# A change to a kernel

A Trainium2 kernel in Tile for eight cores. Each change is traced through the code before it is run; then its result is given, and at the end why.

## The inputs

From the reference program:

~~~python
D_MODEL = 1024
BATCH = 1
SEQ = 2048
DEPTH = 1
HEAD_DIM = 64
N_MIXERS = 4
GROUP_WIDTH = D_MODEL // N_MIXERS
N_GROUP_HEADS = GROUP_WIDTH // HEAD_DIM
MIX_WIDTH = N_MIXERS * GROUP_WIDTH
N_IN_SLICES = 13
IN_WIDTH = N_IN_SLICES * GROUP_WIDTH
DILATED_PAIRS = ((128, 1), (512, 4), (2048, 16))
ATT_BLOCK = 128
SGU_CHUNK = 128
POOL_SIZES = (2, 4, 8, 16)
POOL_CH = GROUP_WIDTH // len(POOL_SIZES)
RET_CHUNK = 128
NORM_EPS = 1e-6
kernel_name = "hymba_hybrid_dilated_sgu_pool_retention"
_drawn_inputs = setup_float32
def setup_float32(seed: int = 0) -> dict:
    key = jax.random.key(0)
    ks = jax.random.split(key, 12)
    f32 = jnp.float32
    nrm = lambda k, shape: jax.random.normal(k, shape, f32)
    return {
        "x": nrm(ks[0], (BATCH, SEQ, D_MODEL)),
        "pre_g": 1.0 + 0.05 * nrm(ks[1], (DEPTH, D_MODEL)),
        "w_in": nrm(ks[2], (DEPTH, D_MODEL, IN_WIDTH)) * D_MODEL ** -0.5,
        "sgu_g": 1.0 + 0.05 * nrm(ks[3], (DEPTH, GROUP_WIDTH)),
        "sgu_w": nrm(ks[4], (DEPTH, N_GROUP_HEADS, SGU_CHUNK, SGU_CHUNK)) * SGU_CHUNK ** -0.5,
        "sgu_b": 1.0 + 0.05 * nrm(ks[5], (DEPTH, N_GROUP_HEADS, SGU_CHUNK)),
        "pool_w": nrm(ks[6], (DEPTH, len(POOL_SIZES), POOL_CH, POOL_CH)) * POOL_CH ** -0.5,
        "pool_scale": 1.0 + 0.1 * nrm(ks[7], (DEPTH, GROUP_WIDTH)),
        "ret_g": 1.0 + 0.05 * nrm(ks[8], (DEPTH, GROUP_WIDTH)),
        "w_out": nrm(ks[9], (DEPTH, MIX_WIDTH, D_MODEL)) * MIX_WIDTH ** -0.5,
        "post_g": 1.0 + 0.05 * nrm(ks[10], (DEPTH, D_MODEL)),
    }
def setup_float32(seed=0):
    import zlib
    import numpy as np
    out = dict(_drawn_inputs(seed))
    spreads = {}
    factors = {}
    for name, (base, spread) in spreads.items():
        noise = np.random.default_rng([zlib.crc32(name.encode()), seed]).standard_normal(out[name].shape)
        drawn = base * np.exp(spread * noise) if base else spread * noise
        out[name] = __import__('jax').numpy.asarray(drawn.astype(out[name].dtype))
    for name, factor in factors.items():
        out[name] = (out[name] * factor).astype(out[name].dtype)
    return out
def setup_inputs():
    return {k: jnp.asarray(v).astype(jnp.bfloat16) for k, v in setup_float32(0).items()}
~~~

## The kernel

This version passes the check below. Parts that the changes do not touch are left out, as marked.

~~~python
from contextlib import ExitStack
import ml_dtypes
import numpy as np
import concourse.bass as bass
import concourse.tile as tile
from concourse import mybir
from concourse.masks import make_identity
from concourse.libnrt import PhysicalAddress, get_dma_mask_from_physical, logical_to_physical_core_id
ALL8 = ("core_a", "core_b", "hbm")
BF = mybir.dt.bfloat16
F32 = mybir.dt.float32
AF = mybir.ActivationFunctionType
OP = mybir.AluOpType
NEG = -1e30
EPS = 1e-6
SL = {n: i for i, n in enumerate(
    ("aq", "ak", "av", "ag", "bu", "bv", "bg", "cx", "cg", "dq", "dk", "dv", "dg"))}
def input_shard_spec():
    return {"x": (None, ALL8, None)}
def _common():
    p = np.arange(128)[:, None]
    f = np.arange(128)[None, :]
# ... lines 23 to 55 left out
def _percore():
    blocks, aug = [], []
    off = {}
    for c in range(8):
# ... lines 60 to 64 left out
        for w in (2, 4, 8, 16):
            cnt = np.minimum(f + 1, w) if c == 0 else np.full_like(f, w)
            bm.append(((f >= p) & (f - p < w)) / cnt - (f == p))
        cols["bm0"] = np.concatenate(bm, 1)
# ... lines 69 to 89 left out
        for k, v in cols.items():
            off[k] = (o, v.shape[1])
            o += v.shape[1]
        blocks.append(np.concatenate(list(cols.values()), 1))
        slope = 2.0 ** (-2.0 * (hh + 1))
        u = np.arange(1024)
        own = 2 * u + b
        t = np.concatenate([own, 2 * u + 1 - b])
        a = np.ones((5, 3072))
        a[0, 0:1024] = 0.0
        a[1, 0:1024] = slope
        a[2, 0:1024] = slope
        a[3, 0:1024] = -slope * (own // 128 * 128)
        a[4, 0:1024] = -slope * (own % 128)
        a[1, 1024:] = t // 128 * 128
        a[2, 1024:] = t % 128
        aug.append(a)
    return (np.stack(blocks).astype(ml_dtypes.bfloat16), off,
            np.stack(aug).astype(ml_dtypes.bfloat16))
def kernel(tc: tile.TileContext, ins: dict, outs: list) -> None:
# ... lines 110 to 117 left out
    with ExitStack() as es:
        sb = es.enter_context(tc.sbuf_pool(name="sb", bufs=1))
# ... lines 120 to 123 left out
        T = {}
        def mm(*args, **kw):
            T["mm"] = tc.keep_in_program_order(nc.tensor.matmul(*args, **kw)).ins
        def inorder(ins):
            tc.keep_in_program_order(ins)
        def tr(*args):
            tc.keep_in_program_order(nc.tensor.transpose(*args))
        def bank():
            return pmm.tile([128, 512], F32, tag="mm", name="mm")
        def sbank():
            return pss.tile([128, 512], F32, tag="s", name="s")
        idt = sb.tile([128, 128], BF, name="idt")
        make_identity(nc, idt[:])
        ident = idt[:]
        pid = nc.gpsimd.partition_id()
        warm = sb.tile([128, 1], F32, name="warm")
        nc.vector.memset(warm[:], 0.0)
        nc.scalar.activation(out=warm[:], in_=warm[:], func=AF.Exp)
        wz = sb.tile([128, 512], BF, name="wz")
        nc.vector.memset(wz[:], 0.0)
        wps = sbank()
        def warm_up(n):
            for _ in range(n):
                mm(wps[:], lhsT=wz[:, 0:128], rhs=wz[:], start=True, stop=True)
        warm_up(5)
        def load(after=False, **kw):
            d = tc.keep_in_program_order(nc.sync.dma_start(**kw))
            if after:
                tc.add_manual_dep(d.ins, T["mm"].name, mybir.DependencyInfo(
                    mybir.DependencyClass.Sync, mybir.DependencyReason.DATA), reason="load after")
        xt = sb.tile([128, 2, 1024], BF, name="xt")
        vec8 = sb.tile([8, 128], BF, name="vec8")
        vec4 = sb.tile([4, 128], BF, name="vec4")
# ... lines 157 to 160 left out
        W = {}
        wbuf = [sb.tile([128, 8, 256], BF, name=f"w{i}") for i in range(9)]
        def load_w(n, i, after=False):
            W[n] = wbuf[i]
            load(after=after, out=W[n][:],
                 in_=ins["w_in"][0, :, SL[n] * 256:(SL[n] + 1) * 256].rearrange("(k p) c -> p k c", p=128))
        for i, n in enumerate(("aq", "ak", "av", "dk")):
            load_w(n, i)
        pt = sb.tile([128, ptab.shape[2]], BF, name="pt")
        qx = sb.tile([128, 1024], BF, name="qx")
        kx = sb.tile([128, 2, 1024], BF, name="kx")
        at = atab_d[bass.ds(pid, 1), :, :].rearrange("o p f -> (o p) f")
        nc.gpsimd.dma_start(out=qx[64:69, :], in_=at[:, 0:1024])
        nc.gpsimd.dma_start(out=kx[64:69, :, :], in_=at[:, 1024:3072].rearrange("p (o u) -> p o u", o=2))
        nc.gpsimd.dma_start(out=pt[:], in_=ptab_d[bass.ds(pid, 1), :, :].rearrange("o p f -> (o p) f"))
        ct = sb.tile([128, ctab.shape[1]], BF, name="ct")
        c1 = coff["zeta"][0] + coff["zeta"][1]
        load(out=ct[:, 0:c1], in_=ctab_d[:, 0:c1])
        sguw = sb.tile([128, 4, 128], BF, name="sguw")
        sgug = sb.tile([128, 256], BF, name="sgug")
        sgb = sb.tile([128, 2, 128], BF, name="sgb")
        plw = sb.tile([128, 2, 128], BF, name="plw")
        wo = [sb.tile([128, 2, 1024], BF, name=f"wo{k}") for k in range(4)]
        nc.vector.memset(plw[:], 0.0)
        def small_loads():
            load(out=vec4[0:2, :], in_=ins["pool_scale"][0, :].rearrange("(k p) -> k p", p=128))
            load(out=vec4[2:4, :], in_=ins["ret_g"][0, :].rearrange("(k p) -> k p", p=128))
            load(out=sguw[:], in_=ins["sgu_w"][0].rearrange("g t s -> t g s"))
            load(out=sgug[:], in_=ins["sgu_g"][0, :].partition_broadcast(128))
            for g in range(4):
                q = (g % 2) * 64
                load(out=sgb[q:q + 64, g // 2, :], in_=ins["sgu_b"][0, g, :].partition_broadcast(64))
                load(out=plw[q:q + 64, g // 2, q:q + 64], in_=ins["pool_w"][0, g])
        x64 = sb.tile([128, 2, 512], BF, name="x64")
        postg2 = sb.tile([128, 512], BF, name="postg2")
        x32 = sb.tile([128, 4, 256], BF, name="x32")
        postg4 = sb.tile([128, 256], BF, name="postg4")
        def load_ends():
            for c2 in range(2):
                p, cs = slice(64 * c2, 64 * c2 + 64), slice(512 * c2, 512 * c2 + 512)
                load(after=True, out=postg2[p, :], in_=ins["post_g"][0, cs].partition_broadcast(64))
                load(out=x64[p, :, :], in_=xin[0, 0:128, cs].rearrange("(i p) d -> p i d", p=64))
        def load_quarters():
            for c4 in range(4):
                p, cs = slice(32 * c4, 32 * c4 + 32), slice(256 * c4, 256 * c4 + 256)
                load(after=True, out=postg4[p, :], in_=ins["post_g"][0, cs].partition_broadcast(32))
                load(out=x32[p, :, :], in_=xin[0, 128:256, cs].rearrange("(i p) d -> p i d", p=32))
        def load_wo(k):
            load(after=True, out=wo[k][:],
                 in_=ins["w_out"][0, k * 256:(k + 1) * 256, :].rearrange("(k p) c -> p k c", p=128))
        def C(k):
            o, w = coff[k]
            return ct[:, o:o + w]
        def Pc(k):
            o, w = poff[k]
            return pt[:, o:o + w]
        def rstd_of(dst, ms, n):
            return nc.gpsimd.tensor_tensor(out=dst, in0=ms, in1=mhalf[:, 0:n], op=OP.pow)
        epsc = sb.tile([128, 1], F32, name="epsc")
        nc.vector.memset(epsc[:], EPS)
        mhalf = sb.tile([128, 8], F32, name="mhalf")
        nc.vector.memset(mhalf[:], -0.5)
        one1 = sb.tile([128, 1], BF, name="one1")
        nc.vector.memset(one1[:], 1.0 / 64)
        ss = sb.tile([128, 2, 2], F32, name="ss")
        ms = sb.tile([128, 2], F32, name="ms")
        rs = sb.tile([128, 2], F32, name="rs")
        rhl = sb.tile([128, 2, 2], BF, name="rhl")
        RB = sb.tile([128, 256], F32, name="RB")
        xg = sb.tile([128, 8, 256], BF, name="xg")
        xT = sb.tile([128, 8, 256], BF, name="xT")
        vec = sb.tile([128, 12], F32, name="vec")
        def squares(t):
            ja = rot.tile([128, 512], BF, tag="pT", name="jk")
            tc.keep_in_program_order(
                nc.scalar.activation(out=ja[:], in_=xt[:, t, 0:512], func=AF.Square, scale=1.0 / 32,
                                     accum_out=ss[:, t, 0:1]))
            jd = rot.tile([128, 512], BF, tag="pg", name="pg")
            tc.keep_in_program_order(
                nc.vector.tensor_tensor_reduce(out=jd[:], in0=xt[:, t, 512:1024], in1=xt[:, t, 512:1024],
                                               scale=1.0 / 1024, scalar=EPS, op0=OP.mult, op1=OP.add,
                                               accum_out=ss[:, t, 1:2]))
        def transposes(t):
            tps = []
            for pool, tag, k0, k1 in ((pmm, "mm", 0, 5), (pss, "s", 5, 8)):
                tp = pool.tile([128, 1024], BF, tag=tag, name="tp")
                for k in range(k0, k1):
                    tr(tp[:, (k - k0) * 128:(k - k0 + 1) * 128], xt[:, t, k * 128:(k + 1) * 128], ident)
                tps.append(tp)
            return tps
        def scale_x(t, tps):
            tc.keep_in_program_order(
                nc.vector.tensor_tensor(out=xg[:, 0:5, t * 128:(t + 1) * 128],
                                        in0=tps[0][:, 0:640].rearrange("p (k f) -> p k f", k=5),
                                        in1=vec[:, 0:5].unsqueeze(2).to_broadcast([128, 5, 128]), op=OP.mult))
            for k in range(5, 8):
                tc.keep_in_program_order(
                    nc.scalar.activation(out=xg[:, k, t * 128:(t + 1) * 128],
                                         in_=tps[1][:, (k - 5) * 128:(k - 4) * 128],
                                         func=AF.Copy, scale=vec[:, k:k + 1]))
        squares(0)
        vps = pmm.tile([128, 1024], BF, tag="mm", name="vps")
# ... lines 263 to 274 left out
        vaug = sb.tile([128, 46, 128], BF, name="vaug")
        sq = sb.tile([64, 8, 128], BF, name="sq")
        sk = sb.tile([64, 8, 2, 128], BF, name="sk")
        sv = sb.tile([128, 8, 128], BF, name="sv")
        def rms_row():
            ps = sbank()
            for t in range(2):
                for i in range(2):
                    mm(ps[:, t * 128:(t + 1) * 128], lhsT=rhl[:, i, t:t + 1].to_broadcast([128, 128]), rhs=ident,
                       start=i == 0, stop=i == 1)
            nc.scalar.activation(out=RB[:], in_=ps[:, 0:256], func=AF.Copy)
        def lay_out(n, emit):
            banks = []
            for c2, ps in enumerate((bank(), sbank())):
                for k in range(8):
                    mm(ps[:, 0:256], lhsT=W[n][:, k, c2 * 128:(c2 + 1) * 128], rhs=xg[:, k, :],
                       start=k == 0, stop=k == 7)
                banks.append(ps)
            if n == "aq":
                rms_row()
            for c2, ps in enumerate(banks):
                emit(c2, [[x[64 * hp:64 * hp + 64, 0:256].rearrange("p (u b) -> p b u", b=2) for x in (ps, RB)]
                          for hp in range(2)])
        def emit_q(c2, srcs):
            for hp, (src, rb) in enumerate(srcs):
                h = 2 * c2 + hp
                nc.vector.scalar_tensor_tensor(out=sq[:, 2 * h:2 * h + 2, :], in0=src, scalar=0.125, in1=rb,
                                               op0=OP.mult, op1=OP.mult)
        def emit_k(c2, srcs):
            for hp, (src, rb) in enumerate(srcs):
                nc.vector.tensor_tensor(out=sk[:, 2 * (2 * c2 + hp), :, :], in0=src, in1=rb, op=OP.mult)
            d = sk[:, 4 * c2:4 * c2 + 4, :, :].rearrange("p (h b) o u -> p h b o u", h=2)
            for o in range(2):
                nc.scalar.activation(out=d[:, :, 1, o, :], in_=d[:, :, 0, 1 - o, :], func=AF.Copy)
        def emit_v(c2, srcs):
            for hp, (src, rb) in enumerate(srcs):
                h = 2 * c2 + hp
                nc.vector.tensor_tensor(out=sv[0:64, 2 * h:2 * h + 2, :], in0=src, in1=rb, op=OP.mult)
            d = sv[:, 4 * c2:4 * c2 + 4, :].rearrange("p (h b) u -> p h b u", h=2)
            for b in range(2):
                nc.scalar.activation(out=d[64:128, :, b, :], in_=d[0:64, :, 1 - b, :], func=AF.Copy)
        rv = sb.tile([128, 1024], BF, name="rv")
        lay_out("aq", emit_q)
        rbx = RB[:].unsqueeze(1)
        def norm_x(e, k0, k1):
            tc.keep_in_program_order(e.tensor_tensor(out=xT[:, k0:k1, :], in0=xg[:, k0:k1, :],
                                                     in1=rbx.to_broadcast([128, k1 - k0, 256]), op=OP.mult))
        norm_x(nc.gpsimd, 0, 2)
        norm_x(nc.gpsimd, 2, 4)
        lay_out("ak", emit_k)
        norm_x(nc.vector, 4, 6)
# ... lines 326 to 330 left out
        with tc.collective(replica_groups=groups, shared_outs=[qx[0:64, :], kx[0:64, :, :], rv[:]], sems=3) as cc:
# ... lines 332 to 337 left out
            for i, d in enumerate((qx[0:64, :], kx[0:64, :, :], rv[:])):
                cc.wait_inc(cc.sems[i], incs[i], acquire=[d], expected_ns=1500)
        tc.keep_in_program_order(nc.gpsimd.memset(vaug[:, :, 64:128], 1.0))
        def tile_of(name, shape, dt=BF):
            T[name] = sb.tile(shape, dt, name=name)
            return T[name]
        yT = tile_of("yT", [128, 8, 256])
        def proj_ch(n):
            ps = bank()
            for c2 in range(2):
                for k in range(8):
                    mm(ps[:, c2 * 256:(c2 + 1) * 256], lhsT=W[n][:, k, c2 * 128:(c2 + 1) * 128],
                       rhs=xT[:, k, :], start=k == 0, stop=k == 7)
                    yield 131
            T["ps"] = ps
        def proj_tok(n):
            ps = bank()
            for t in range(2):
                for k in range(8):
                    mm(ps[:, t * 256:(t + 1) * 256], lhsT=xT[:, k, t * 128:(t + 1) * 128],
                       rhs=W[n][:, k, :], start=k == 0, stop=k == 7)
                    yield 131
            T["ps"] = ps
        def q64(t):
            return slice(64 * t, 64 * t + 64)
        GATES = {"bg": ("bm", 2), "cg": ("pyT", 4), "dg": ("onT", 6), "ag": (None, 0)}
        def gate(n, t):
            ps = sbank() if n == "ag" else bank()
            for c2 in range(2):
                for k in range(8):
# ... lines 368 to 371 left out
            if n != "ag":
                sil = rot.tile([128, 2, 64], BF, tag=f"s{n}", name=f"s{n}")
# ... lines 374 to 379 left out
            sil = rot.tile([64, 2, 128], BF, tag="sag", name="sag")
# ... lines 381 to 388 left out
        def copy_of(n, name, proj):
            yield from proj(n)
            dst = tile_of(name, [128, 2, 256])[:].rearrange("p a b -> p (a b)")
            if n == "dq":
                inorder(nc.vector.tensor_copy(out=dst, in_=T["ps"][:]))
            else:
                nc.scalar.activation(out=dst, in_=T["ps"][:], func=AF.Copy)
        def dk_tok():
            tp = pmm.tile([128, 1024], BF, tag="mm", name="tp")
            for t in range(2):
                for c2 in range(2):
                    tr(tp[:, t * 256 + c2 * 128:t * 256 + c2 * 128 + 128], T["dkT"][:, c2, t * 128:(t + 1) * 128], ident)
                    yield 66
            nc.vector.tensor_tensor(out=tile_of("dkz", [128, 2, 256])[:],
                                    in0=tp[:, 0:512].rearrange("p (t c) -> p t c", t=2),
                                    in1=C("zeta").unsqueeze(1).to_broadcast([128, 2, 256]), op=OP.mult)
        def states():
# ... lines 406 to 415 left out
            Ssend = sb.tile([64, 256], BF, name="Ssend")
# ... lines 417 to 429 left out
        def scale_states():
            Sall, Sc = T["Sall"], tile_of("Sc", [128, 4, 256])
            for i in range(2):
                inorder(nc.gpsimd.tensor_tensor(
                    out=Sc[64 * i:64 * i + 64].rearrange("p r (h e) -> p (r h) e", h=4),
                    in0=Sall[:, 4 * i:4 * i + 4, :].rearrange("p r (h e) -> p (r h) e", h=4),
                    in1=Pc("coef")[0:64, 16 * i:16 * i + 16].unsqueeze(2).to_broadcast([64, 16, 64]), op=OP.mult))
        def inner():
            dqx = tile_of("dqx", [128, 2, 256])
            inorder(nc.gpsimd.tensor_tensor(
                out=dqx[:].rearrange("p c (t i) -> p c t i", t=2),
                in0=T["dqT"][:].rearrange("p c (t i) -> p c t i", t=2),
# ... lines 442 to 456 left out
        def bv_part():
            yield from proj_tok("bv")
            ps = T["ps"]
            bvn = sb.tile([128, 2, 256], BF, name="bvn")
            st6 = sb.tile([128, 2, 6], F32, name="st6")
            mv = sb.tile([128, 2, 2], F32, name="mv")
            vare = sb.tile([128, 2], F32, name="vare")
            brs = sb.tile([128, 2], F32, name="brs")
# ... lines 465 to 469 left out
            for t in range(2):
                nc.vector.tensor_scalar(out=bvn[:, t, :], in0=ps[:, t * 256:(t + 1) * 256], scalar1=mv[:, t, 0:1],
                                        scalar2=brs[:, t:t + 1], op0=OP.subtract, op1=OP.mult)
            nc.gpsimd.tensor_tensor(out=tile_of("bvg", [128, 2, 256])[:], in0=bvn[:],
                                    in1=sgug[:].unsqueeze(1).to_broadcast([128, 2, 256]), op=OP.mult)
        def sgu_w():
            tp = pmm.tile([128, 1024], BF, tag="mm", name="tp")
            for g in range(4):
                tr(tp[:, g * 128:(g + 1) * 128], sguw[:, g, :], ident)
                yield 66
            nc.vector.tensor_tensor(out=tile_of("swT", [128, 4, 128])[:],
                                    in0=tp[:, 0:512].rearrange("p (g t) -> p g t", g=4),
                                    in1=C("triu").unsqueeze(1).to_broadcast([128, 4, 128]), op=OP.mult)
# ... lines 483 to 496 left out
        def pooling():
            pl, cx, halo = bank(), T["cx"], T["halo"]
            for t, gp, halo_part, gq in [(t, gp, hp, gq) for t in range(2) for gp in range(2)
                                         for hp in range(2) for gq in range(2)]:
                g, q, o = 2 * gp + gq, gq * 64, gp * 256 + t * 128
                cs = slice(g * 64, (g + 1) * 64)
                if not halo_part:
                    main = (Pc("bm0") if t == 0 else C("bm"))[:, g * 128:(g + 1) * 128]
                    mm(pl[q:q + 64, o:o + 128], lhsT=cx[:, t, cs], rhs=main, start=True, stop=False)
                else:
                    prevt, tab = (halo[:, cs], Pc("bh")) if t == 0 else (cx[:, 0, cs], C("boff"))
                    mm(pl[q:q + 64, o:o + 16], lhsT=prevt, rhs=tab[:, g * 16:(g + 1) * 16], start=False, stop=True)
            yield 800
            nc.scalar.activation(out=tile_of("plT", [128, 512])[:], in_=pl[:], func=AF.Copy)
        def pool_out():
            py = bank()
            for c2 in range(2):
                mm(py[:, c2 * 256:(c2 + 1) * 256], lhsT=plw[:, c2, :], rhs=T["plT"][:, c2 * 256:(c2 + 1) * 256],
                   start=True, stop=True)
                yield 131
            pyT = tile_of("pyT", [128, 2, 256])
            for c2 in range(2):
                nc.scalar.activation(out=pyT[:, c2, :], in_=py[:, c2 * 256:(c2 + 1) * 256], func=AF.Copy,
                                     scale=vec[:, 8 + c2:9 + c2])
        quart = sb.tile([128, 128], F32, name="quart")
        def cross_state():
            nc.gpsimd.tensor_copy(out=quart[:], in_=C("quart"))
            prevp = bank()
            for r in range(4):
# ... lines 526 to 534 left out
        def retain():
            ofs = [bank(), bank()]
            def of_ap(t, h):
                o = t * 128 + (h // 2) * 64
                return ofs[h % 2][:, o:o + 64]
# ... lines 540 to 555 left out
            rst = sb.tile([128, 8, 6], F32, name="rst")
            rmv = sb.tile([128, 8, 2], F32, name="rmv")
            rva = sb.tile([128, 8], F32, name="rva")
            rrs = sb.tile([128, 8], F32, name="rrs")
# ... lines 560 to 568 left out
        on = sb.tile([128, 8, 64], BF, name="on")
        def ret_norm(t):
            r = slice(4 * t, 4 * t + 4)
            inorder(nc.vector.tensor_tensor(out=on[:, r, :], in0=T["of"][:, r, :],
                                            in1=T["rrs"][:, r].unsqueeze(2).to_broadcast([128, 4, 64]), op=OP.mult))
        def ret_out():
            tp = pss.tile([128, 1024], BF, tag="s", name="tp")
            onf = on[:].rearrange("p i e -> p (i e)")
            for t in range(2):
                for c2 in range(2):
                    tr(tp[:, c2 * 256 + t * 128:c2 * 256 + t * 128 + 128],
                       onf[:, t * 256 + c2 * 128:t * 256 + c2 * 128 + 128], ident)
                    yield 66
            onT = tile_of("onT", [128, 2, 256])
            for c2 in range(2):
                nc.scalar.activation(out=onT[:, c2, :], in_=tp[:, c2 * 256:(c2 + 1) * 256], func=AF.Copy,
                                     scale=vec[:, 10 + c2:11 + c2])
        def late_vecs():
            vps = pmm.tile([128, 1024], BF, tag="mm", name="vps")
            tr(vps[:, 0:4], vec4[:], ident[0:4, 0:4])
            yield 60
            nc.scalar.activation(out=vec[:, 8:12], in_=vps[:, 0:4], func=AF.Copy)
        def v_tiles():
# ... lines 592 to 594 left out
            for g0 in range(0, 31, 8):
                m = min(8, 31 - g0)
                tp = pmm.tile([128, 1024], BF, tag="mm", name="tp")
                for i in range(m):
                    tr(tp[:, i * 128:(i + 1) * 128], vsrc[g0 + i], ident)
                    yield 66
                w = 64 if g0 < 16 else 128
                dst = vaug[:, g0:g0 + m, 0:64] if g0 < 16 else vaug[:, 2 * g0 - 16:2 * g0 - 16 + 2 * m, 0:64]
                if g0 >= 16:
                    dst = dst.rearrange("p (i o) d -> p i o d", o=2)
                    src = tp[:, 0:128 * m].rearrange("p (i o d) -> p i o d", o=2, d=64)
                else:
                    src = tp[:, 0:128 * m].rearrange("p (i d) -> p i d", d=128)[:, :, 0:64]
                nc.scalar.activation(out=dst, in_=src, func=AF.Copy)
        def pieces():
            yield from copy_of("dk", "dkT", proj_ch)
# ... lines 611 to 648 left out
        def fill(ns):
            while ns > 0:
                took = next(work, None)
                if took is None:
                    return
                ns -= took
        def drain(piece):
            for _ in piece:
                pass
        def need(key):
            while key not in T:
                next(work)
        qa, ka = qx[0:69, :], kx[0:69, :, :]
        def keys1(kt, kb, o):
            return kt[:, o, 64 * kb:64 * kb + 128]
        def keys2(kt, n, r):
            return kt[:, 0, 256 * n + r:256 * n + 256:2]
        def keys3(kt, r):
            return kt[:, 0, r:1024:8]
        mx = sb.tile([128, 24], F32, name="mx")
        def rowmax(src, mask, col, w, rows=slice(0, 128)):
            scr = rot.tile([128, 256], BF, tag="scr", name="scr")
            so_ = scr[rows, 0:w]
            if len(src.shape) == 3:
                so_ = so_.rearrange("p (o u) -> p o u", o=2)
            nc.vector.tensor_tensor_reduce(out=so_, in0=src, in1=mask, scale=1.0, scalar=-3e38,
                                           op0=OP.add, op1=OP.max, accum_out=mx[rows, col:col + 1])
        fill(2600)
        s0 = [pot.tile([128, 512], F32, tag=f"OT{i}", name=f"s0{i}") for i in range(2)]
        def pass1_br1(j):
            s = (s0 + T.get("s", []))[j // 2][:, 256 * (j % 2):256 * (j % 2) + 256]
            sj = s.rearrange("p (o u) -> p o u", o=2)
            for hf in range(2):
                u0 = 128 * j + 64 * hf - 64
                o = 64 if u0 < 0 else 0
                mm(sj[64 * hf:64 * hf + 64, :, o:128], lhsT=qa[:, 128 * j + 64 * hf:128 * j + 64 * hf + 64],
                   rhs=ka[:, :, u0 + o:u0 + 128], start=True, stop=True)
            return j, sj
        def rowmax_br1(j, sj):
            mk = Pc("msk1").rearrange("p (o u) -> p o u", o=2)
            if j == 0:
                rowmax(sj[0:64, :, 64:128], mk[0:64, :, 64:128], j, 128, slice(0, 64))
                rowmax(sj[64:128], mk[64:128], j, 256, slice(64, 128))
            else:
                rowmax(sj, mk, j, 256)
        for js in (range(0, 4), range(4, 8)):
            if js[0]:
                T["s"] = [sbank(), sbank()]
            for x in [pass1_br1(j) for j in js]:
                rowmax_br1(*x)
            fill(450)
        for n in range(4):
            s = sbank()
            o = 0 if n > 0 else 128
            for r in range(2):
                kk = ka[:, 0, max(256 * n - 256, 0) + r:256 * n + 256:2]
                mm(s[:, r * 256 + o:r * 256 + 256], lhsT=qa[:, 256 * n + r:256 * n + 256:2], rhs=kk,
                   start=True, stop=True)
            for r in range(2):
                rowmax(s[:, r * 256 + o:r * 256 + 256], C("msk2")[:, o:256], 8 + n * 2 + r, 256 - o)
            fill(650)
        for r4 in range(2):
            s = sbank()
            rs4 = range(4 * r4, 4 * r4 + 4)
            for r in rs4:
                c0 = (r % 4) * 128
                mm(s[:, c0:c0 + 128], lhsT=qa[:, r:1024:8], rhs=keys3(ka, r), start=True, stop=True)
            for r in rs4:
                c0 = (r % 4) * 128
                rowmax(s[:, c0:c0 + 128], C("msk2")[:, 128:256], 16 + r, 128)
            if r4 == 0:
                fill(800)
        nmx = sb.tile([128, 24], BF, name="nmx")
        tc.keep_in_program_order(
            nc.vector.tensor_scalar(out=nmx[:], in0=mx[:], scalar1=-1.0, scalar2=None, op0=OP.mult))
        fill(1700)
        OT = [pot.tile([128, 8, 64], F32, tag=f"OT{i}", name=f"OT{i}") for i in range(2)]
        mrow = sb.tile([128, 2, 8, 64], F32, name="mrow")
        den = sb.tile([128, 2, 512], BF, name="den")
        nc.gpsimd.memset(den[0:64], 0.0)
        rcb = sb.tile([128, 2, 4], BF, name="rcb")
        rec = sb.tile([64, 2, 512], F32, name="rec")
        so = [sb.tile([64, 8, 64], BF, name=f"so{hf}") for hf in range(2)]
        ro = [sb.tile([64, 8, 64], BF, name=f"ro{hf}") for hf in range(2)]
        qb = qa.rearrange("p (j x) -> p j x", x=128)
        def bcol(c):
            return nmx[:, c:c + 1].to_broadcast([128, 65])
        def bank3():
            return sbank()[:].rearrange("p (j x) -> p j x", x=64)
        def maxima(hf):
            h0, h1 = 64 * hf, 64 * hf + 64
            mr = mrow[64:65, hf]
            R = bank3()
            for j in range(8):
                mm(R[0:65, j, :], lhsT=bcol(j), rhs=ident[:, h0:h1], start=True, stop=True)
            nc.scalar.activation(out=mr, in_=R[64:65], func=AF.Copy)
            R = bank3()
            for n in range(4):
                for r in range(2):
                    mm(R[0:65, 2 * n:2 * n + 2, r:64:2], lhsT=bcol(8 + 2 * n + r),
                       rhs=ident.rearrange("p (a x) -> p a x", a=2)[:, :, 32 * hf:32 * hf + 32],
                       start=True, stop=True)
            nc.vector.tensor_tensor(out=mr, in0=R[64:65], in1=mr, op=OP.min)
            R = bank3()
            for r in range(8):
                mm(R[0:65, :, r:64:8], lhsT=bcol(16 + r),
                   rhs=ident.rearrange("p (a x) -> p a x", a=8)[:, :, 8 * hf:8 * hf + 8], start=True, stop=True)
            nc.vector.tensor_tensor(out=qx[64:65, :].rearrange("p (j x) -> p j x", x=128)[:, :, h0:h1],
                                    in0=R[64:65], in1=mr, op=OP.min)
        def groups_of(hf):
            h0, h1 = 64 * hf, 64 * hf + 64
            O = OT[hf]
            yield (C(f"cap3{hf}"), None,
                   [(keys3(ka, r), qb[:, :, h0 + r:h1:8], 8 + r, O[:, :, r:64:8]) for r in range(8)])
            for g in range(2):
                tl = []
                for j in range(4 * g, 4 * g + 4):
                    kb = max(2 * j + hf - 1, 0)
                    tl += [(keys1(ka, kb, o), qb[:, j, h0:h1], 16 + 2 * kb + o, O[:, j, :]) for o in range(2)]
                yield Pc("cap1"), (Pc("cap1z") if g + hf == 0 else None), tl
            for g in range(2):
                yield (C(f"cap2{hf}"), None,
                       [(keys2(ka, n + o, r), qb[:, 2 * n:2 * n + 2, h0 + r:h1:2], 2 * (n + o) + r,
                         O[:, 2 * n:2 * n + 2, r:64:2])
                        if n + o >= 0 else None for n in (2 * g, 2 * g + 1) for r in range(2) for o in (-1, 0)])
        def like(ap, other):
            return ap.rearrange("p (a b) -> p a b", a=other.shape[1]) if len(other.shape) == 3 else ap
        def probs(cap, cap0, tiles):
            s = sbank()
            w = cap.shape[1]
            z = cap0 is not None
            if z:
                mm(s[:, 0:w], lhsT=ident, rhs=cap0, start=True, stop=False, skip_group_check=True)
            mm(s[:, z * w:512].rearrange("p (a b) -> p a b", b=w), lhsT=ident,
               rhs=cap.unsqueeze(1).to_broadcast([128, 512 // w - z, w]), start=not z, stop=False,
               skip_group_check=True)
            last = max(i for i, x in enumerate(tiles) if x)
            for i, x in enumerate(tiles):
                if x:
                    mm(like(s[:, i * 64:(i + 1) * 64], x[1]), lhsT=x[0], rhs=x[1], start=False, stop=i == last,
                       skip_group_check=True)
            pT = rot.tile([128, 512], BF, tag="pT", name="pT")
            nc.scalar.activation(out=pT[:], in_=s[:], func=AF.Exp)
            return pT
        begun = set()
        def weigh(hf, pT, tiles):
            for i, x in enumerate(tiles):
                if x:
                    mm(x[3], lhsT=vaug[:, x[2], :], rhs=like(pT[:, i * 64:(i + 1) * 64], x[3]),
                       start=hf not in begun, stop=False, skip_group_check=True)
                    begun.add(hf)
        def den_cols(hf):
            O = OT[hf]
            with tc.high_priority():
                nc.scalar.activation(out=den[64:128, hf, :], in_=O[64:128].rearrange("p j x -> p (j x)"), func=AF.Copy)
            fill(700)
            cols = sbank()
            for i in range(4):
                mm(cols[:, i:i + 1], lhsT=den[:, hf, i * 128:(i + 1) * 128], rhs=one1[:],
                   start=True, stop=True)
            with nc.allow_low_precision("a probability's denominator in bf16"), tc.high_priority():
                inorder(nc.vector.reciprocal(out=rcb[:, hf, :], in_=cols[:, 0:4]))
        def den_rows(hf):
            O = OT[hf]
            rb = sbank()
            for i in range(4):
                mm(rb[:, i * 128:(i + 1) * 128], lhsT=rcb[:, hf, i:i + 1].to_broadcast([128, 128]),
                   rhs=ident, start=True, stop=True)
            with tc.high_priority():
                nc.scalar.activation(out=rec[:, hf, :], in_=rb[0:64, :], func=AF.Copy)
                nc.vector.tensor_tensor(out=so[hf][:].rearrange("p j x -> p (j x)"),
                                        in0=O[0:64].rearrange("p j x -> p (j x)"), in1=rec[:, hf, :], op=OP.mult)
            with tc.collective(replica_groups=groups, shared_outs=[ro[hf][:]], sems=1) as cc:
                inc = cc.remote_dma_broadcast_einops(ro[hf][:], so[hf][:], remote_sem=cc.sems[0],
                                                     rearrange="R p S u -> S p R u")
                cc.wait_inc(cc.sems[0], inc, acquire=[ro[hf][:]], expected_ns=1500)
        maxima(0)
        fill(1500)
        maxima(1)
        need("vaug")
        todo = [(hf, g) for hf in range(2) for g in groups_of(hf)]
        waiting = []
        for i, (hf, g) in enumerate(todo):
            waiting.append((hf, probs(*g), g[2]))
            if len(waiting) > 1:
                fill(450)
                weigh(*waiting.pop(0))
            if i == 6:
                den_cols(0)
            if i == 8:
                den_rows(0)
        fill(400)
        weigh(*waiting.pop(0))
        fill(300)
        den_cols(1)
        inorder(nc.scalar.activation(out=warm[:], in_=warm[:], func=AF.Silu))
        fill(600)
        den_rows(1)
        fill(1e9)
        PARTS = ((0, 64), (64, 64), (128, 32), (160, 32), (192, 32), (224, 32))
        evt = [sb.tile([128, 8, 1024], BF, name=f"every{i}") for i in range(2)]
        every = [evt[i % 2][0 if i < 2 else 32 + 32 * (i // 2):64 + 32 * (i // 2)] for i in range(6)]
        fin = [sb.tile([128, 512], BF, name=f"fin{i}") for i in range(2)]
        pairs = [sb.tile([128, 2, 256], BF, name=f"fins{i}") for i in range(2)]
        fin += [pairs[i][:, j, :] for i in range(2) for j in range(2)]
        fss = sb.tile([128, 6], F32, name="fss")
        fsw = sb.tile([128, 6], F32, name="fsw")
        fms = sb.tile([128, 6], F32, name="fms")
        frs = sb.tile([128, 6], F32, name="frs")
        TWO = (range(1, 4), range(4, 8))
        SETS = [(range(1, 8),), TWO, TWO, TWO, TWO, TWO]
        sem0 = [sum(len(x) for x in SETS[:i]) for i in range(6)]
        def send_home(cc, i):
            t0, m = PARTS[i]
            w = 8 * m
            blocks = [(slice(c * w, c * w + w), slice(c * m, c * m + m)) for c in range(128 // m)]
            own = outs[0][0, 0:256, :]
            ov = outs[0].rearrange("o (c r) d -> r (o c) d", c=8)[t0:t0 + m]
            for arm in tc.SwitchCoreId([mybir.EngineType.Pool, mybir.EngineType.SP], n=512):
                rank = arm.logical % 8
                home = logical_to_physical_core_id(arm.logical - rank, arm.node_id_4, trn_type="TRN2")
                pa = PhysicalAddress.from_phys(home)
                if rank:
                    of_set = next(n for n, x in enumerate(SETS[i]) if rank in x)
                    there = dict(rid=pa.rid, pnc=pa.pnc, write_sem=cc.sems[sem0[i] + of_set].sem)
                    cc.remote_dma_fused([bass.RemoteDMATransfer(
                        dma_engine_mask=get_dma_mask_from_physical(arm.pa.phys, home),
                        pieces=[([bass.Src(fin[i][p, :])], [bass.Dst(every[i][:, rank, cs], **there)])
                                for cs, p in blocks])], local_sem=cc.sems[11] if i == 5 else None)
                    if i == 5:
                        cc.wait_inc(cc.sems[11], get_dma_mask_from_physical(arm.pa.phys, home).bit_count(),
                                    acquire_for_writing=[fin[i][:, :]], block_collective=True)
                    continue
                if i == 0:
                    cc.wait_entry_barrier(synchronizes=[e[:] for e in evt])
                if i < 2:
                    for cs, p in blocks:
                        nc.sync.dma_start(out=own[t0:t0 + m, cs], in_=fin[i][p, :])
                own_rows = [(own[t0 - 32:t0 + 32, cs].rearrange("(i p) d -> p i d", p=32), pairs[i // 2 - 1][p, :, :])
                            for cs, p in blocks] if i in (3, 5) else ()
                for o, src in own_rows if i == 5 else ():
                    nc.gpsimd.dma_start(out=o, in_=src)
                for n, ranks in enumerate(SETS[i]):
                    total = 0
                    for r in ranks:
                        src = logical_to_physical_core_id(arm.logical + r, arm.node_id_4, trn_type="TRN2")
                        total += get_dma_mask_from_physical(src, home).bit_count()
                    rs_ = slice(ranks.start, ranks.stop, ranks.step)
                    part = every[i][:, rs_, :]
                    cc.wait_inc(cc.sems[sem0[i] + n], total, acquire=[part])
                    nc.sync.dma_start(out=ov[:, rs_, :], in_=part)
                for o, src in own_rows if i == 3 else ():
                    nc.sync.dma_start(out=o, in_=src)
        KS = (2, 3, 4, 5, 6, 7, 0, 1)
        def out_ks(i, ps, ks):
            t0, m = PARTS[i]
            w = 8 * m
            for k in ks:
                for c in range(128 // m):
                    mm(ps[m * c:m * c + m, 0:w], lhsT=yT[:, k, t0:t0 + m],
                       rhs=wo[k // 2][:, k % 2, c * w:(c + 1) * w], start=k == KS[0], stop=k == KS[-1])
            return ps[:, 0:w]
        def squares_of(i, ps):
            jk = rot.tile([128, 512], BF, tag="pT", name="jk")
            inorder(nc.scalar.activation(out=jk[:, 0:ps.shape[1]], in_=ps, func=AF.Square, scale=1.0 / 32,
                                 accum_out=fss[:, i:i + 1]))
        def rms_of(i):
            q = fss[:, i:i + 1]
            if PARTS[i][1] == 64:
                sw = fsw[:, i:i + 1]
                for h in (0, 64):
                    inorder(nc.vector.tensor_copy(out=sw[h:h + 64, :], in_=q[64 - h:128 - h, :]))
                inorder(nc.vector.tensor_scalar(out=fms[:, i:i + 1], in0=q, scalar1=sw, scalar2=EPS,
                                                op0=OP.add, op1=OP.add))
            else:
                sums = bank()
                mm(sums[:, 0:1], lhsT=quart[:], rhs=q, start=True, stop=True)
                if i > 3:
                    inorder(nc.scalar.activation(out=fms[:, i:i + 1], in_=sums[:, 0:1], func=AF.Sqrt, bias=epsc[:]))
                    inorder(nc.vector.reciprocal(out=frs[:, i:i + 1], in_=fms[:, i:i + 1]))
                    return
                inorder(nc.vector.tensor_scalar(out=fms[:, i:i + 1], in0=sums[:, 0:1], scalar1=EPS, scalar2=None,
                                                op0=OP.add))
            inorder(rstd_of(frs[:, i:i + 1], fms[:, i:i + 1], 1))
        def gain(i, ps):
            z = rot.tile([128, 512], BF, tag="pg", name="pg")[:, 0:ps.shape[1]]
            inorder(nc.vector.tensor_tensor(out=z, in0=ps, in1=(postg2 if ps.shape[1] == 512 else postg4)[:],
                                            op=OP.mult))
            return z
        def finish(cc, i, z):
            inorder(nc.vector.scalar_tensor_tensor(out=fin[i][:, :], in0=z, scalar=frs[:, i:i + 1],
                                                   in1=x64[:, i, :] if i < 2 else x32[:, i - 2, :],
                                                   op0=OP.mult, op1=OP.add))
            send_home(cc, i)
        with tc.collective(replica_groups=groups, shared_outs=[e[:] for e in evt], sems=12) as cc:
            for i in range(2):
                ps = out_ks(i, sbank(), KS)
                squares_of(i, ps)
                rms_of(i)
                drain(gate("bg", i + 1))
                z = gain(i, ps)
                drain(gate("cg", i + 1))
                finish(cc, i, z)
                drain(gate("dg", i + 1))
                drain(gate("ag", i + 1))
            for i in (2, 4):
                ps, qs = sbank(), sbank()
                if i == 2:
                    out_ks(i, ps, KS[:4])
                    out_ks(i + 1, qs, KS[:4])
                    ps = out_ks(i, ps, KS[4:])
                    squares_of(i, ps)
                    qs = out_ks(i + 1, qs, KS[4:])
                    squares_of(i + 1, qs)
                    z = gain(i, ps)
                    rms_of(i)
                    finish(cc, i, z)
                    drain(gate("bg", 3))
                    rms_of(i + 1)
                    drain(gate("cg", 3))
                    zq = gain(i + 1, qs)
                    drain(gate("dg", 3))
                    drain(gate("ag", 3))
                    inorder(nc.scalar.activation(out=warm[:], in_=warm[:], func=AF.Sqrt))
                    finish(cc, i + 1, zq)
                else:
                    out_ks(i, ps, KS[:6])
                    out_ks(i + 1, qs, KS[:1])
                    ps = out_ks(i, ps, KS[6:])
                    squares_of(i, ps)
                    z = gain(i, ps)
                    qs = out_ks(i + 1, qs, KS[1:])
                    rms_of(i)
                    squares_of(i + 1, qs)
                    finish(cc, i, z)
            rms_of(5)
            zq = gain(5, qs)
            finish(cc, 5, zq)
~~~

## The check

Each version is built for the chip and then run in the instruction-level simulator with its race detector on. The run must end, and the outputs must be finite and agree with the reference within bounds. A version can fail by a data race, a semaphore race, a deadlock, NaN or inf, wrong values, a read of memory that it has not written, or a refusal by the build. The simulator fills memory that was never written with NaN and refuses most reads of bytes that still belong to an earlier tile. Tile gives a tile its slot at its first write; tiles of one tag take their slots in the order in which the code first writes them, while other ready work may be reordered; a deadlock over slots is found when the kernel is built.

## Change 1, to the kernel above

~~~diff
--- before.py
+++ after.py
@@ -850,7 +850,7 @@
         every = [evt[i % 2][0 if i < 2 else 32 + 32 * (i // 2):64 + 32 * (i // 2)] for i in range(6)]
         fin = [sb.tile([128, 512], BF, name=f"fin{i}") for i in range(2)]
         pairs = [sb.tile([128, 2, 256], BF, name=f"fins{i}") for i in range(2)]
-        fin += [pairs[i][:, j, :] for i in range(2) for j in range(2)]
+        fin += [pairs[0][:, 0, :], pairs[0][:, 1, :], pairs[1][:, 0, :], sb.tile([128, 256], BF, name="finx")]
         fss = sb.tile([128, 6], F32, name="fss")
         fsw = sb.tile([128, 6], F32, name="fsw")
         fms = sb.tile([128, 6], F32, name="fms")
~~~

### Trace

1. The diff has one hunk with one line. `fin[2]`, `fin[3]` and `fin[4]` stay as `pairs[0][:, 0, :]`, `pairs[0][:, 1, :]` and `pairs[1][:, 0, :]`. `fin[5]` changes from `pairs[1][:, 1, :]` to a new tile `finx`, [128, 256] BF, 512 bytes per partition in pool `sb`. No semaphore, PSUM bank, loop or tag is altered; `pairs` itself keeps its shape.

2. List order. The old comprehension with i outer and j inner gave (0,0), (0,1), (1,0), (1,1), so indices 2, 3, 4, 5. The new list gives the same for 2 to 4. Index 5 is a tile object rather than an access pattern. Uses are `fin[i][:, :]` and `fin[i][p, :]`, and both index a tile of two dimensions, as `fin[0]` and `fin[1]`, also tiles, already are. The shape agrees with PARTS[5] = (224, 32): w = 256.

3. Who writes the new tile? `finish(cc, 5, zq)` runs `scalar_tensor_tensor(out=fin[5][:, :], in0=z, scalar=frs[:, 5:6], in1=x32[:, 3, :])`. All 128 partitions by 256 columns of `finx` are written. `pairs[1][:, 1, :]` was written by this instruction before; now no line writes it.

4. Who reads `pairs[1]`? In `send_home`, `own_rows = [(own[t0 - 32:t0 + 32, cs].rearrange("(i p) d -> p i d", p=32), pairs[i // 2 - 1][p, :, :]) ...] if i in (3, 5) else ()`. For i = 3 the index is 3 // 2 - 1 = 0: `pairs[0]`, rows 128 to 191, both halves written by `finish` 2 and 3. For i = 5 it is 5 // 2 - 1 = 1: `pairs[1][p, :, :]`, rows 192 to 255, with both j = 0 and j = 1. Half j = 0 is `fin[4]`, written. Half j = 1 has no writer left.

5. Could another line fill half j = 1? The printed uses of `pairs` are its allocation, the `fin` line and `own_rows`. The left-out ranges all lie before `PARTS`, so before `pairs` is created, and pieces driven later by `gate` write under `T` and their own tiles. No memset covers `pairs`. So 128 partitions by 512 bytes of `pairs[1]` stay unwritten.

6. Is the read reached? For rank 0, the arm passes `if rank:` without `continue`, skips `i == 0` and `i < 2`, and comes to `for o, src in own_rows if i == 5 else (): nc.gpsimd.dma_start(out=o, in_=src)`. With m = 32 there are 4 blocks; block c = 0 has p = slice(0, 32), cs = slice(0, 256), and the source is [32, 2, 256] of `pairs[1]`. Its second half is never-written SBUF. The destination is rows 224 to 255 of the output, columns 0 to 255; blocks 1 to 3 cover the other columns. Core 0 executes this arm, so it happens on every schedule.

7. How would it show? The simulator fills never-written memory with NaN. The pool has bufs=1 and `pairs[1]` has its own tag, so its bytes are not another tile's unless freed ones are reused. A plain DMA copies the bytes to DRAM. The transfer is to a bf16 output, so a NaN would land in rows 224 to 255 of core 0's output, unless the simulator refuses the uninitialised read itself. The check lists a read of memory the version has not written as its own failure, and this read is exactly that, coming before the output is judged.

8. Could the build object first? Tile tracks the slot at the first write, and `pairs[1]` has a first write by `finish` 4 on half j = 0, so the tile has a slot and a tracked writer; the read depends on that. The missing half raises no slot question. Space grows by 512 bytes per partition; the total cannot be formed with lines left out, and the growth is small.

9. Remaining places. For the remote cores, `bass.Src(fin[5][p, :])` reads `finx`, written by `finish` 5, and `acquire_for_writing=[fin[i][:, :]]` names the same tile, so ranks 1 to 7 send right data. The receive into `every[5]` and its waits keep their counts: SETS[5] has two sets, semaphores 9 and 10, and local semaphore 11 is unchanged. On rank 0 the own-row DMA no longer depends on `finish` 5, which removes an order but reads no bytes that `finish` 5 writes, so no race arises from it.

10. Weighing. The one fault is certain on every schedule: rank 0's last own-row DMA reads `pairs[1][:, 1, :]`, which lost its only writer. The forecast is a read of never-written memory, with NaN in rows 224 to 255 of the output as the alternative appearance of the same fault.

Verdict before the run: it reads memory that it has not written, or goes out of bounds (chance of passing: 2 in 100).

### Result

The version read memory that it had not written, or went out of bounds.

~~~text
concourse.bass_interp.WorkerFailure: Worker process crashed during simulation: 1 (exit code 1)
Worker 1 raised RuntimeError: Attempt to read data for sbuf tensor fins1_1185 (id: 144) accessed memory that's partially uninitialized
~~~

## Trying a fix

Steps 4 to 6 found it: `fins1` in the message is `pairs[1]`, partially unwritten because `fin[5]` is now `finx`, while `own_rows` for i = 5 takes both halves. The repair must take rows 192 to 223 from `fin[4]` and rows 224 to 255 from `fin[5]`.

~~~diff
--- before.py
+++ after.py
@@ -885,6 +885,9 @@
                     for cs, p in blocks:
                         nc.sync.dma_start(out=own[t0:t0 + m, cs], in_=fin[i][p, :])
-                own_rows = [(own[t0 - 32:t0 + 32, cs].rearrange("(i p) d -> p i d", p=32), pairs[i // 2 - 1][p, :, :])
-                            for cs, p in blocks] if i in (3, 5) else ()
+                own_rows = [(own[t0 - 32:t0 + 32, cs].rearrange("(i p) d -> p i d", p=32), pairs[0][p, :, :])
+                            for cs, p in blocks] if i == 3 else ()
+                if i == 5:
+                    own_rows = [(own[PARTS[k][0]:PARTS[k][0] + 32, cs], fin[k][p, :])
+                                for k in (4, 5) for cs, p in blocks]
                 for o, src in own_rows if i == 5 else ():
                     nc.gpsimd.dma_start(out=o, in_=src)
~~~

Each of the eight copies for i = 5 moves [32, 256] from a tile half or tile that `finish` 4 or 5 writes completely, into disjoint rows or columns of the output. The i = 3 copies keep their source, and no collective count changes. The added risk is four more Pool DMAs inside the arm, on completion semaphores that Tile assigns, and 512 more bytes per partition from `finx`. Both are small, so the version should pass. Chance of passing: 93 in 100.

The patched version passed the check.

The run confirms that with rows 192 to 223 taken from `fin[4]` and rows 224 to 255 from `fin[5]` the check passes; the patched version was not run on a chip. The patch cures the fault and keeps `finx`. It gives up the single copy per block over both halves: core 0 now issues eight own-row copies for i = 5 instead of four. The copies for i = 3 needed no mending, since both halves of `pairs[0]` are written.

## Why change 1 failed

The rule that decides comes from the check's text: a version can fail by a read of memory that it has not written. Before the change, `finish` 4 and `finish` 5 wrote the two halves that the copy read through the parent tile, and `fin[5]` was a view of that tile. A chip would be harmed too (not run): by the code, the DMA would send whatever lay in 512 bytes per partition to output rows 224 to 255, and the true rows, held in `finx`, would reach core 0's own output by no line.

The trace in hindsight. The forecast was right, and steps 4 to 6 decided it. The numbers recount: 5 // 2 - 1 = 1, four blocks of 32 partitions, 512 bytes, rows 224 to 255, semaphores 9 and 10 for the last part. Step 5 leans on left-out ranges. All of them stand before `pairs` is allocated, but `gate`, which has left-out lines, is called after that, so their place alone does not exclude a write. The message settles it: part of `fins1` was still unwritten when it was read. The result settles the doubt of step 7: the simulator refuses the read itself, before any output is judged. It also bears out step 8: the build did not object, since the run reached the simulator.

To carry over. When one entry of a list of views is moved to a new tile, look for reads that go through the parent tile rather than through the list, and check that every part they cover still has a writer.
